# A change to a kernel

A Trainium2 kernel in Tile. Each change is traced through the code before it is run; then its result is given, and at the end why.

## The inputs

From the reference program:

~~~python
D_MODEL = 1024
BATCH = 1
SEQ = 256
DEPTH = 2
GRID_W = 64
CTX_LEN = 256
N_MIXERS = 2
CHUNK = 128
D_FF = 2816
FFN_RES = 0.5
NORM_EPS = 1e-6
N_MOD = 9
M_HEADS = 8
M_DK = D_MODEL // 16
M_DV = D_MODEL // M_HEADS
M_QK = M_HEADS * M_DK
M_V = M_HEADS * M_DV
CONV_W = 5
M_IN = 2 * M_QK + 2 * M_V + 4 * M_HEADS
M_INIT = -1e30
R_HEADS = 4
R_DK = D_MODEL // R_HEADS
R_DV = 2 * R_DK
R_QK = R_HEADS * R_DK
R_V = R_HEADS * R_DV
R_IN = 2 * R_QK + 2 * R_V
ROPE_BASE = 10000.0
N_A = (DEPTH + 1) // 2
N_B = DEPTH // 2
kernel_name = "hybrid_mlstm_retention_macaron_dit"
F32 = jnp.float32
_drawn_inputs = setup_inputs
def setup_inputs(seed: int = 0) -> dict:
    key = jax.random.key(seed)
    ks = jax.random.split(key, 20)
    nrm = lambda k, shape, s: jax.random.normal(k, shape, F32) * s
    x = nrm(ks[0], (BATCH, SEQ, D_MODEL), 1.0)
    c = nrm(ks[1], (BATCH, D_MODEL), 1.0)
    ctx = nrm(ks[2], (BATCH, CTX_LEN, D_MODEL), 1.0)
    c_ctx = nrm(ks[3], (D_MODEL,), 1.0)
    mod_w = nrm(ks[4], (DEPTH, D_MODEL, N_MOD * D_MODEL), 0.5 * D_MODEL ** -0.5)
    mod_b = nrm(ks[5], (DEPTH, N_MOD * D_MODEL), 0.01)
    norm_g = 1.0 + nrm(ks[6], (DEPTH, 3, D_MODEL), 0.01)
    ffn_w13 = nrm(ks[7], (DEPTH, 2, D_MODEL, 2 * D_FF), D_MODEL ** -0.5)
    ffn_w2 = nrm(ks[8], (DEPTH, 2, D_FF, D_MODEL), D_FF ** -0.5)
    m_w_in = nrm(ks[9], (N_A, D_MODEL, M_IN), D_MODEL ** -0.5)
    f_bias = jnp.linspace(3.0, 6.0, M_HEADS, dtype=F32)
    zero_h = jnp.zeros((M_HEADS,), F32)
    m_gate_b = jnp.concatenate([zero_h, f_bias, zero_h, f_bias]) + nrm(ks[10], (N_A, 4 * M_HEADS), 0.1)
    m_conv_w = nrm(ks[11], (N_A, CONV_W, 2 * M_QK), CONV_W ** -0.5)
    m_norm_g = 1.0 + nrm(ks[12], (N_A, M_V), 0.01)
    m_w_out = nrm(ks[13], (N_A, M_V, D_MODEL), M_V ** -0.5)
    r_w_in = nrm(ks[14], (N_B, D_MODEL, R_IN), D_MODEL ** -0.5)
    decay0 = jnp.log(jnp.exp2(5.0 + jnp.arange(R_HEADS, dtype=F32)) - 1.0)
    r_decay = decay0 + nrm(ks[15], (N_B, 2, R_HEADS), 0.05)
    r_norm_g = 1.0 + nrm(ks[16], (N_B, R_V), 0.01)
    r_w_out = nrm(ks[17], (N_B, R_V, D_MODEL), R_V ** -0.5)
    final_g = 1.0 + nrm(ks[18], (D_MODEL,), 0.01)
    return {"x": x, "c": c, "ctx": ctx, "c_ctx": c_ctx, "mod_w": mod_w, "mod_b": mod_b,
            "norm_g": norm_g, "ffn_w13": ffn_w13, "ffn_w2": ffn_w2, "m_w_in": m_w_in,
            "m_gate_b": m_gate_b, "m_conv_w": m_conv_w, "m_norm_g": m_norm_g, "m_w_out": m_w_out,
            "r_w_in": r_w_in, "r_decay": r_decay, "r_norm_g": r_norm_g, "r_w_out": r_w_out,
            "final_g": final_g}
def setup_inputs(seed=0):
    import zlib
    import numpy as np
    out = dict(_drawn_inputs(seed))
    spreads = {}
    factors = {'mod_b': 3.616, 'norm_g': 8.0, 'm_norm_g': 8.0, 'r_norm_g': 8.0, 'final_g': 5.807}
    for name, (base, spread) in spreads.items():
        noise = np.random.default_rng([zlib.crc32(name.encode()), seed]).standard_normal(out[name].shape)
        drawn = base * np.exp(spread * noise) if base else spread * noise
        out[name] = __import__('jax').numpy.asarray(drawn.astype(out[name].dtype))
    for name, factor in factors.items():
        out[name] = (out[name] * factor).astype(out[name].dtype)
    return out
~~~

## The kernel

This version passes the check below. Parts that the changes do not touch are left out, as marked.

~~~python
from contextlib import ExitStack
import numpy as np
import concourse.bacc as bacc
import concourse.bass as bass
import concourse.tile as tile
from concourse import mybir
from concourse.bass_utils import run_bass_kernel_spmd
F32 = mybir.dt.float32
F32R = mybir.dt.float32r
AF = mybir.ActivationFunctionType
ALU = mybir.AluOpType
AX = mybir.AxisListType
PSUM = bass.MemoryType.PSUM
DM = 1024
KT = 8
DFF = 2816
NT = 512
EPS = 1e-6
NEG = -1e30
def shape_consts():
    i = np.arange(128)
    s, t = i[:, None], i[None, :]
# ... lines 23 to 36 left out
    row, col = (tok // 64).astype(np.float32), (tok % 64).astype(np.float32)
# ... lines 38 to 40 left out
def kernel(**inputs):
    A = {k: np.asarray(v) for k, v in inputs.items()}
# ... lines 43 to 66 left out
    dr = {k: nc.dram_tensor(k, v.shape, F32, kind="ExternalInput").ap() for k, v in arrays.items()}
    out = nc.dram_tensor("out", (256, 1024), F32, kind="ExternalOutput").ap()
# ... lines 69 to 72 left out
def build(nc, tc, dr, out):
    V, S, G, TE = nc.vector, nc.scalar, nc.gpsimd, nc.tensor
    es = ExitStack()
    def pool(name, bufs=1, st=es, **k):
        return st.enter_context(tc.tile_pool(name=name, bufs=bufs, **k))
# ... lines 78 to 86 left out
    def bankA():
        return psA.tile([128, 512], F32, name="A", tag="A")
    def bankY():
        return psY.tile([128, 512], F32, name="Y", tag="Y")
    def t2k(dtype=F32, n=512):
        return tmp.tile([128, 520], dtype, name="t", tag="t")[:, :n]
    def in_order():
        return tc.manual_schedule(engines={mybir.EngineType.PE})
    def seg(s):
        return slice(s * 256, s * 256 + 256)
    V.memset(fill.tile([128, 24], F32, name="fill"), 0.0)
    ident = const.tile([128, 128], F32, name="ident")
    nc.gpsimd.dma_start(out=ident, in_=dr["c1"][:, 0:128])
    cst = const.tile([128, 258], F32, name="cst")
    nc.gpsimd.dma_start(out=cst, in_=dr["c1"][:, 128:386])
    up, low = cst[:, 0:128], cst[:, 128:256]
    ones = const.tile([128, 128], F32, name="ones")
    V.memset(ones, 1.0)
    mhalf = const.tile([128, 16], F32, name="mhalf")
    V.memset(mhalf, -0.5)
    VT = const.tile([128, 256], F32, name="VT")
    XT = const.tile([128, KT, NT], F32, name="XT")
    xh = const.tile([128, KT, NT], F32R, name="xh")
    xl = const.tile([128, KT, NT], F32R, name="xl")
    MD = [const.tile([128, 2, 72], F32, name=f"MD{l}") for l in range(2)]
    GP = [const.tile([128, 2, 3, 8], F32, name=f"GP{l}") for l in range(2)]
    GT = [const.tile([128, 2, 3, 8], F32, name=f"GT{l}") for l in range(2)]
    SC = const.tile([128, 32], F32, name="SC")[:, :16]
    NG = VT[:, 16:64]
    FG = VT[:, 64:72]
    CW = VT[:, 72:112]
    MB = VT[:, 112:256]
    def split2(src, hi, lo):
        S.activation(out=hi, in_=src, func=AF.Copy)
        return V.tensor_tensor(out=lo, in0=src, in1=hi.bitcast(F32), op=ALU.subtract)
    def mm3(ps, l, r, first, last):
        TE.matmul(ps, l[0], r[0], start=first, stop=False)
        TE.matmul(ps, l[0], r[1], start=False, stop=False)
        return TE.matmul(ps, l[1], r[0], start=False, stop=last)
    def rstd_of(ms, n, scale):
        a = small.tile([128, 16], F32, name="rsa")[:, :n]
        V.tensor_scalar(out=a, in0=ms, scalar1=scale, scalar2=EPS, op0=ALU.mult, op1=ALU.add)
        b = small.tile([128, 16], F32, name="rsb")[:, :n]
        G.tensor_tensor(out=b, in0=a, in1=mhalf[:, :n], op=ALU.pow)
        return b
    def norm_tile(N, s, k):
        src = XT[:, k, seg(s)]
        keep = k in (0, 6, 7)
        sq = nrm.tile([128, 256], F32, name="nacc" if keep else "nsq", bufs=4 if keep else 2)
        S.activation(out=sq, in_=src, func=AF.Square)
        if keep:
            N.setdefault(s, []).append(sq)
        else:
            G.tensor_tensor(out=N[s][0], in0=N[s][0], in1=sq, op=ALU.add)
    def norm_rstd(N, s, ps):
        for t in range(2):
            for i, a in enumerate(N[s]):
                TE.matmul(ps[:, 256 + t:257 + t], a[:, t * 128:(t + 1) * 128], ones[:, 0:1],
                          start=(i == 0), stop=(i == len(N[s]) - 1))
        return rstd_of(ps[:, 256:258], 2, 1.0 / DM)
    def norm_bcast(r, ps):
        for t in range(2):
            TE.matmul(ps[:, t * 128:(t + 1) * 128], r[:, t:t + 1].to_broadcast([128, 128]), ident,
                      start=True, stop=True)
        return ps[:, 0:256]
# ... lines 152 to 165 left out
    def norm_seg(N, s, l, j):
        ps = bankA() if s == 0 else bankY()
        norm_apply(s, l, j, norm_bcast(norm_rstd(N, s, ps), ps))
    def accum(k, ps, gate, s):
        V.scalar_tensor_tensor(out=XT[:, k, seg(s)], in0=ps, scalar=gate[:, s, k:k + 1], in1=XT[:, k, seg(s)],
                               op0=ALU.mult, op1=ALU.add)
    def mods_finish(l, ns, ws):
        for n in ns[::2]:
            j, e = n // 6, n // 2 % 3
            for w in ws:
                m = MD[l][:, w, n * 4:n * 4 + 8]
                if e == 1:
                    V.scalar_tensor_tensor(out=GP[l][:, w, j], in0=m, scalar=1.0,
                                           in1=NG[:, (l * 3 + j) * 8:(l * 3 + j) * 8 + 8], op0=ALU.add, op1=ALU.mult)
                if e == 2:
                    V.tensor_scalar(out=GT[l][:, w, j], in0=m, scalar1=(1.0 if j == 1 else 0.5), scalar2=None,
                                    op0=ALU.mult)
    def mod_pieces(groups, mp):
        pieces = [(l, g, f) for l, g in groups for f in range(g[0] * 4, g[-1] * 4 + 4)]
        raw = {}
        def need(l, f):
            return (1,) if l == 1 and f >= 40 else (0, 1)
        def load(i):
            l, g, f = pieces[i]
            raw[i] = mp["r"].tile([128, DM], F32, name="mr", tag="mr")
            nc.sync.dma_start(out=raw[i], in_=dr["mod_t"][l, f * 128:(f + 1) * 128, :])
        def add(i):
            l, g, f = pieces[i]
            for q in range(i, min(i + 3, len(pieces))):
                if q not in raw:
                    load(q)
            for w in need(l, f):
                V.tensor_tensor_reduce(out=mp["j"], in0=raw[i], in1=mp["c"][:, w], scale=1.0,
                                       scalar=MB[:, l * 72 + f:l * 72 + f + 1], op0=ALU.mult, op1=ALU.add,
                                       accum_out=MD[l][:, w, f:f + 1])
            if f == g[-1] * 4 + 3:
                for n in g[::2]:
                    mods_finish(l, (n,), need(l, n * 4))
        def piece(i):
            def fn(W):
                with tc.issue_after(state["lo"].ins):
                    add(i)
            return (fn, None, None)
        return [piece(i) for i in range(len(pieces))]
    def spread(res, extra, marks):
        mixed, done = [], 0
        for i, r in enumerate(res):
            mixed.append(r)
            want = 0
            for (i0, n0), (i1, n1) in zip(marks, marks[1:]):
                if i + 1 > i0:
                    want = n0 + (n1 - n0) * (min(i + 1, i1) - i0) // (i1 - i0)
            mixed.extend(extra[done:want])
            done = max(done, want)
        return mixed
    def ffn(l, which, segs, groups, on_tile, on_seg, first="seg"):
# ... lines 222 to 226 left out
        P = {}
# ... lines 228 to 231 left out
        def start(W):
            if groups:
# ... lines 234 to 236 left out
                else:
                    mp["c"] = mc = pool("mc", 1, st).tile([128, 2, DM], F32, name="mc")
                    mp["j"] = pool("mj", 1, st).tile([128, DM], mybir.dt.bfloat16, name="mj")
# ... lines 240 to 242 left out
            if shift:
                G.memset(pool("gf", 1, st).tile([128, shift], F32, name="gf"), 0.0)
# ... lines 245 to 249 left out
        for d0, nd in parts:
            for p in range(d0, d0 + nd, 2):
                sv = {}
                for ab in range(2):
# ... lines 254 to 272 left out
                    def done(p=p, ab=ab, sv=sv):
                        ps = sv["ps", ab]
                        for m in range(2):
                            if ab == 0:
                                sv[m] = P["s"].tile([128, 512], F32, name="s", tag="s")
                                S.activation(out=sv[m][:, a:z], in_=ps[m][:, a:z], func=AF.Silu)
                            else:
                                g = P["s"].tile([128, 512], F32, name="s", tag="s")
                                V.tensor_tensor(out=g[:, a:z], in0=sv[m][:, a:z], in1=ps[m][:, a:z], op=ALU.mult)
                                gh = P["g"].tile([128, 512], F32R, name="gh", tag="gh")
                                gl = P["g"].tile([128, 512], F32R, name="gl", tag="gl")
                                split2(g[:, a:z], gh[:, a:z], gl[:, a:z])
                                gs[p + m] = (gh, gl)
                    def fn(W, half=half, done=done, by_seg=p == 0 and first == "seg" and len(segs) > 1):
                        half(W, 0)
                        if not by_seg:
                            half(W, 1)
                        done()
                    if first == "k" and p == 0:
                        def fn0(W, ab=ab, sv=sv):
                            sv["ps", ab] = U["ps", ab] = {m: bankA() for m in range(2)}
                            first_products[ab](W)
# ... lines 295 to 302 left out
            for mg in range(2):
                Y = {}
# ... lines 305 to 311 left out
                    def products(W, Y, b, e, k0, nk, first, stop, done, Wm=None):
                        for h0 in range(0, nk, 2):
                            for m in range(4):
                                for k in range(h0, h0 + 2):
                                    i = mm3(Y[m][:, b:e], [W(i, k)[:, m * 128:(m + 1) * 128] for i in range(2)],
                                            [x[:, b:e] for x in gs[k0 + k]], first and k == 0, stop and k == nk - 1)
                                if stop and h0 + 2 == nk:
                                    done(m)
                            if h0 == 0 and Wm:
                                Wm.mid()
                        return i
                    def fn(W, k0=k0, nk=nk, mg=mg, Y=Y, f=f, last=last, fin=fin, stop=stop):
                        if f:
                            Y.update({m: bankY() for m in range(4)})
                        def done(m):
                            for s in segs:
                                accum(mg * 4 + m, Y[m][:, seg(s)], GT[l][:, :, j], s)
                                if fin and last:
                                    on_tile(s, mg * 4 + m)
                        products(W, Y, a, z, k0, nk, f, stop, done, W)
                        if last and fin and mg == 1:
                            on_seg(segs[0])
                    def fn0(W, k0=k0, nk=nk, Y=Y):
                        Y.update({m: bankA() for m in range(4)})
                        Y["W"] = W, k0, nk
                        products(W, Y, 0, 256, k0, nk, True, False, None, W)
                    def fn1(W, k0=k0, nk=nk, Y=Y):
                        W0, k00, nk0 = Y["W"]
                        def done(s):
                            def fn(m):
                                accum(4 + m, Y[m][:, seg(s)], GT[l][:, :, j], s)
                                on_tile(s, 4 + m)
                            return fn
# ... lines 345 to 368 left out
        S.activation(out=z, in_=src, func=AF.Abs)
        S.activation(out=z, in_=z, func=AF.Exp, scale=-1.0)
        V.tensor_scalar(out=w, in0=z, scalar1=2.0, scalar2=None, op0=ALU.add)
        V.reciprocal(out=w, in_=w)
        V.tensor_tensor(out=w, in0=w, in1=z, op=ALU.mult)
        V.tensor_tensor(out=q, in0=w, in1=w, op=ALU.mult)
        V.tensor_scalar(out=z, in0=q, scalar1=1.0 / 15, scalar2=1.0 / 13, op0=ALU.mult, op1=ALU.add)
# ... lines 376 to 378 left out
        V.tensor_tensor(out=z, in0=z, in1=w, op=ALU.mult)
        V.tensor_scalar(out=m, in0=src, scalar1=0.0, scalar2=None, op0=ALU.min)
        V.scalar_tensor_tensor(out=dst, in0=z, scalar=-2.0, in1=m, op0=ALU.mult, op1=ALU.add)
    def token_major(W, Y, tt, kh):
        for h0 in (0, 2):
            for t in tt:
                for k in (h0, h0 + 1):
                    kk = kh * 4 + k
                    mm3(Y[t], [z[:, kk, t * 128:(t + 1) * 128] for z in (xh, xl)], (W(0, k), W(1, k)),
                        kk == 0, kk == 7)
            if h0 == 0:
                W.mid()
    def mlstm(on_tile, on_seg):
# ... lines 392 to 394 left out
        X = {}
        def start(W):
# ... lines 397 to 401 left out
            X["gb"] = p.tile([32, 1], F32, name="gb")
            nc.gpsimd.dma_start(out=X["gb"], in_=dr["m_gb"])
            X["q"] = p.tile([128, 4, NT], F32, name="q")
            X["k"] = p.tile([128, 4, NT], F32, name="k")
# ... lines 406 to 408 left out
            wgh = X["p2"].tile([128, KT, 128], F32R, name="b4", tag="b4")
            wgl = X["p2"].tile([128, KT, 128], F32R, name="b4", tag="b4")
# ... lines 411 to 415 left out
        def qk(u):
            src = win[:, u * 256:(u + 1) * 256].rearrange("(k p) c -> p k c", p=128)
            def fn(W):
                pp = {m: bankA() for m in range(2)}
                for b, e in ([(0, 256), (256, 512)] if u == 0 else [(0, 512)]):
                    for hf in range(2):
# ... lines 422 to 428 left out
                for m in range(2):
# ... lines 430 to 432 left out
                    G.memset(pad[:, :, 258:260], 0.0)
                    S.activation(out=pad[:, :, 2:258], in_=pp[m].rearrange("p (s t) -> p s t", s=2), func=AF.Copy)
                    cv = t2k()
                    cs = cv.rearrange("p (s t) -> p s t", s=2)
                    V.tensor_scalar(out=cs, in0=pad[:, :, 0:256], scalar1=CW[:, c:c + 1], scalar2=None, op0=ALU.mult)
                    for w in range(1, 5):
                        V.scalar_tensor_tensor(out=cs, in0=pad[:, :, w:w + 256], scalar=CW[:, w * 8 + c:w * 8 + c + 1],
                                               in1=cs, op0=ALU.mult, op1=ALU.add)
                    S.activation(out=X["q" if c < 4 else "k"][:, c % 4, :], in_=cv, func=AF.Silu)
            return (fn, src, "k")
        def vo(u):
            Y = {}
            r = []
            for kh in range(2):
                src = win[kh * 512:(kh + 1) * 512, 1024 + u * 512:1024 + (u + 1) * 512].rearrange(
                    "(k p) c -> p k c", p=128)
                def fn(W, kh=kh):
                    if kh == 0:
                        for t in range(4):
                            Y[t] = bankY()
                        if u < 2:
                            X["v"][u] = X["p"].tile([128, 4, 4, 129], F32, name=f"v{u}")
                            G.memset(X["v"][u][:, :, :, 128:129], 1.0)
                        else:
                            X["so"][u - 2] = X["p"].tile([128, 4, 512], F32, name=f"so{u}")
                            ng = X["p"].tile([128, 512], F32, name="ng", tag="ng")
# ... lines 459 to 463 left out
                    for t in range(4):
                        if kh == 1:
                            if u < 2:
                                S.activation(out=X["v"][u][:, t, :, 0:128],
                                             in_=Y[t].rearrange("p (h e) -> p h e", h=4), func=AF.Copy)
                            else:
                                so = X["so"][u - 2][:, t, :]
                                S.activation(out=so, in_=Y[t], func=AF.Tanh, scale=0.5)
                                V.scalar_tensor_tensor(out=so, in0=so, scalar=1.0, in1=X["ng"],
                                                       op0=ALU.add, op1=ALU.mult)
                r.append((fn, src, "k"))
            return r
        def wout(hh, u):
            src = dr["m_out"][hh * 512:(hh + 1) * 512, u * 512:(u + 1) * 512].rearrange("(k p) c -> p k c", p=128)
            def products(W, Y, u, b, e, done, Wm=None):
                for h0 in (0, 2):
                    for m in range(4):
                        for k in (h0, h0 + 1):
                            kk = hh * 4 + k
                            i = mm3(Y[m][:, b:e], [W(i, k)[:, m * 128:(m + 1) * 128] for i in range(2)],
                                    (xh[:, kk, b:e], xl[:, kk, b:e]), k == 0, k == 3)
                        if h0:
                            done(u, m, Y[m])
                    if h0 == 0 and Wm:
                        Wm.mid()
                return i
            def done(ss):
                def fn(u, m, y):
                    for s in ss:
                        accum(u * 4 + m, y[:, seg(s)], GT[0][:, :, 1], s)
                        if hh == 1:
                            on_tile(s, u * 4 + m)
                return fn
            def fn(W):
                products(W, {m: bankY() for m in range(4)}, u, 0, 512, done((0, 1)), W)
            def fn0(W):
                X["W"] = W
                products(W, {m: bankA() for m in range(4)}, 0, 0, 256, done((0,)), W)
            def fn1(W):
                W0 = X["W"]
                i = products(W, {m: bankA() for m in range(4)}, 1, 0, 256, done((0,)))
                on_seg(0)
                with tc.issue_after(i.ins):
                    products(W0, {m: bankY() for m in range(4)}, 0, 256, 512, done((1,)))
                    W.mid()
                    products(W, {m: bankY() for m in range(4)}, 1, 256, 512, done((1,)))
                on_seg(1)
            return ((fn, src, "k") if hh == 0 else (fn0, src, "k") if u == 0 else (fn1, src, "k2"))
        def part(f, *a):
            return (lambda W: f(X, *a), None, None)
        res += [qk(0), part(gates), qk(2)] + vo(0) + [qk(1), qk(3)]
        v1, v2, v3 = vo(1), vo(2), vo(3)
        def chain(*f):
            def fn(W):
                with in_order():
                    for g in f[:-1]:
                        g[0](None)
                    f[-1][0](W)
            return (fn,) + f[-1][1:]
        res += [part(ktok, 0), part(states, 0), part(intra, 0, 0)] + v1 + [part(intra, 1, 0)] + v2
        res += [part(ktok, 1)] + v3[:1] + [part(states, 1)] + v3[1:]
        res += [part(fin, 0, 0), part(intra, 0, 1), part(fin, 1, 0), wout(0, 0), chain(part(intra, 1, 1), wout(0, 1)), part(fin, 0, 1),
                part(fin, 1, 1), wout(1, 0), wout(1, 1)]
        res.append((lambda W: st.close(), None, None))
        return res
    def gates(X):
        p = X["p"]
        ps = bankY()
# ... lines 532 to 535 left out
        S.activation(out=gr[:32], in_=ps[:32], func=AF.Identity, bias=X["gb"])
        gb = bankA()
        ps = gb[:, 0:128]
        for t in range(4):
            TE.transpose(ps[:, t * 32:(t + 1) * 32], gr[:32, t * 128:(t + 1) * 128], ident[:32, :32])
        pv = ps.rearrange("p (s c d g) -> p d s g c", s=2, c=2, d=2)
        gt = t2k(n=128)
# ... lines 543 to 547 left out
        lf = p.tile([128, 64], F32, name="lf")
        logsig(lf, fr, 64)
        ps = gb[:, 128:256]
        TE.matmul(ps[:, 0:32], up, lf[:, 0:32], start=True, stop=True)
        TE.matmul(ps[:, 32:64], low, lf[:, 32:64], start=True, stop=True)
        TE.matmul(ps[0:1, 64:128], ones[:, 0:1], lf, start=True, stop=True)
        b = p.tile([128, 64], F32, name="b")
        V.tensor_copy(out=b, in_=ps[:, 0:64])
        bl = p.tile([1, 64], F32, name="bl")
        V.tensor_copy(out=bl, in_=ps[0:1, 64:128])
        a = p.tile([128, 64], F32, name="a")
        V.tensor_tensor(out=a, in0=ig, in1=b, op=ALU.subtract)
        ps = gb[:, 256:448]
        TE.transpose(ps[:64, 0:128], a, ident)
        cmt = t2k()
        cm = [cmt[:64, 0:256], cmt[:64, 256:512]]
        G.memset(cmt[:64], -3e38)
        V.tensor_copy(out=cm[0][:, 64:192], in_=ps[:64, 0:128])
        al = p.tile([64, 1], F32, name="al")
        V.reduce_max(out=al, in_=cm[0][:, 64:192], axis=AX.X)
        TE.matmul(ps[0:1, 128:192], al, ident[:64, :64], start=True, stop=True)
        alr = p.tile([1, 64], F32, name="alr")
        V.tensor_copy(out=alr, in_=ps[0:1, 128:192])
        i = 0
        for d in (1, 2, 4, 8, 16, 32, 64):
            V.tensor_tensor(out=cm[1 - i][0:32, 64:192], in0=cm[i][0:32, 64:192], in1=cm[i][0:32, 64 - d:192 - d],
                            op=ALU.max)
            V.tensor_tensor(out=cm[1 - i][32:64, 64:192], in0=cm[i][32:64, 64:192], in1=cm[i][32:64, 64 + d:192 + d],
                            op=ALU.max)
            i = 1 - i
        cmax = cm[i][:, 64:192]
        rows = p.tile([1, 2, 64], F32, name="rows")
        mp, ml = (rows[:, i].rearrange("p (d s h c) -> p d s c h", d=2, s=2, h=8) for i in range(2))
        blv, alv = (z.rearrange("p (d s h c) -> p d s c h", d=2, s=2, h=8) for z in (bl, alr))
        for d in range(2):
            order = [(n // 2, (n % 2) ^ d) for n in range(4)]
            V.memset(mp[:, d, 0, d], NEG)
            for n, (s, c) in enumerate(order):
                V.tensor_tensor(out=ml[:, d, s, c], in0=mp[:, d, s, c], in1=alv[:, d, s, c], op=ALU.max)
                if n < 3:
                    s2, c2 = order[n + 1]
                    V.tensor_tensor(out=mp[:, d, s2, c2], in0=blv[:, d, s, c], in1=ml[:, d, s, c], op=ALU.add)
        ps = gb[:, 0:129]
        TE.matmul(ps[:, 0:128], ones[0:1, :], rows.rearrange("p a r -> p (a r)"), start=True, stop=True)
        TE.matmul(ps[:64, 128:129], rows[:, 0, :], ones[0:1, 0:1], start=True, stop=True)
        mm = p.tile([128, 128], F32, name="mm")
        V.tensor_copy(out=mm, in_=ps[:, 0:128])
        mpc = p.tile([64, 1], F32, name="mpc")
        V.tensor_copy(out=mpc, in_=ps[:64, 128:129])
        nw = t2k(n=256)[:64].rearrange("p (a t) -> p a t", a=2)
        nm = nw[:, 0]
        V.tensor_scalar(out=nm, in0=cmax, scalar1=mpc, scalar2=-1.0, op0=ALU.max, op1=ALU.mult)
        S.activation(out=nw[:, 1], in_=nm, func=AF.Exp, bias=mpc)
        nwd = [X["dr"].tile([64, 128], F32, name=f"nwd{i}") for i in range(2)]
        for i in range(2):
            nc.gpsimd.dma_start(out=nwd[i], in_=nw[:, i])
        ws = p.tile([128, 64], F32, name="ws")
        V.tensor_tensor(out=ws, in0=a, in1=mm[:, 64:128], op=ALU.subtract)
        S.activation(out=ws, in_=ws, func=AF.Exp)
        wp = p.tile([128, 64], F32, name="wp")
        V.tensor_tensor(out=wp, in0=mm[:, 0:64], in1=mm[:, 64:128], op=ALU.subtract)
        S.activation(out=wp, in_=wp, func=AF.Exp)
        ps = gb[:, 256:320]
        TE.transpose(ps[:, 0:64], nm, ident[:64, :64])
        em = p.tile([128, 64], F32, name="em")
        V.tensor_tensor(out=em, in0=ps[:, 0:64], in1=b, op=ALU.subtract)
        S.activation(out=em, in_=em, func=AF.Exp)
        X.update(a=a, nwd=nwd, ws=ws, wp=wp, em=em)
    def ktok(X, hh):
        kt = X["p"].tile([128, 4, 256], F32, name="kt", tag="kt")
        for tt in range(2):
            ps = bankA()
            for t in range(2):
                for m in range(2):
                    TE.transpose(ps[:, (t * 2 + m) * 128:(t * 2 + m + 1) * 128],
                                 X["k"][:, hh * 2 + m, (tt * 2 + t) * 128:(tt * 2 + t + 1) * 128], ident)
            S.activation(out=kt[:, tt * 2:tt * 2 + 2, :].rearrange("p t c -> p (t c)"), in_=ps, func=AF.Copy)
        X["kt"] = kt
    def states(X, hh):
        kt, v = X["kt"], X["v"][hh]
        for n in range(3):
            for d in range(2):
                s, c = n // 2, (n % 2) ^ d
                t = s * 2 + c
                r0 = d * 32 + s * 16 + hh * 8
                kw = t2k(n=256)
                wsv = X["ws"][:, r0:r0 + 8].rearrange("p (h c) -> p c h", c=2)[:, c]
                V.tensor_tensor(out=kw.rearrange("p (h e) -> p h e", h=4),
                                in0=kt[:, t].rearrange("p (h e) -> p h e", h=4),
                                in1=wsv.unsqueeze(2).to_broadcast([128, 4, 64]), op=ALU.mult)
                C = X["p"].tile([128, 2, 129], F32, name=f"C{d}{n}", tag=f"C{d}{n}")
                ps = bankA()[:, :258].rearrange("p (i e) -> p i e", i=2)
                for h in range(4):
                    o = (h % 2) * 64
                    TE.matmul(ps[o:o + 64, h // 2, :], kw[:, h * 64:(h + 1) * 64], v[:, t, h, :], start=True, stop=True)
                if n == 0:
                    V.tensor_copy(out=C, in_=ps)
                else:
                    for h in range(4):
                        o = (h % 2) * 64
                        r = r0 + h * 2 + c
                        V.scalar_tensor_tensor(out=C[o:o + 64, h // 2, :], in0=X["C", d, n - 1][o:o + 64, h // 2, :],
                                               scalar=X["wp"][o:o + 64, r:r + 1], in1=ps[o:o + 64, h // 2, :],
                                               op0=ALU.mult, op1=ALU.add)
                X["C", d, n] = C
    def intra(X, s, hh):
        q, k, v = X["q"], X["k"], X["v"][hh]
        ti = [slice(s * 256 + c * 128, s * 256 + c * 128 + 128) for c in range(2)]
        sb = []
        for g in range(2):
            ps = bankA()
            o = g * 64
            for i in range(2):
                for c in range(2):
                    x = (i * 2 + c) * 128
                    TE.matmul(ps[:, x:x + 128], k[o:o + 64, hh * 2 + i, ti[c]], q[o:o + 64, hh * 2 + i, ti[c]],
                              start=True, stop=True)
            sb.append(ps.rearrange("p (i t) -> p i t", i=2))
        hs = X["p2"].tile([128, 2, 4, 128], F32, name="hs", tag="hs")
        X["hs"][s, hh] = hs
        for d in range(2):
            r0 = d * 32 + s * 16 + hh * 8
            E = X["p2"].tile([128, 8, 128], F32, name="b4", tag="b4")
            nc.gpsimd.dma_start(out=E, in_=X["nwd"][0][r0:r0 + 8].partition_broadcast(128))
            WI = t2k().rearrange("p (i t) -> p i t", i=2)
            for g in range(2):
                nc.gpsimd.dma_start(
                    out=WI[g * 64:g * 64 + 64],
                    in_=X["nwd"][1][r0:r0 + 8].rearrange("(i g c) t -> g i (c t)", g=2, c=2)[g].partition_broadcast(64))
            sg = 1 - 2 * d
            G.affine_select(out=E, in_=E, pattern=[[0, 8], [sg, 128]], base=0, channel_multiplier=-sg,
                            compare_op=ALU.is_ge, fill=NEG)
            for x in range(8):
                S.activation(out=E[:, x], in_=E[:, x], func=AF.Exp, bias=X["a"][:, r0 + x:r0 + x + 1])
            Ev = E.rearrange("p (i g c) t -> p g i (c t)", i=2, g=2)
            for g in range(2):
                V.scalar_tensor_tensor(out=Ev[:, g], in0=sb[g], scalar=0.125, in1=Ev[:, g], op0=ALU.mult, op1=ALU.mult)
            V.scalar_tensor_tensor(out=WI, in0=q[:, hh * 2:hh * 2 + 2, seg(s)], scalar=0.125, in1=WI,
                                   op0=ALU.mult, op1=ALU.mult)
            emv = X["em"][:, r0:r0 + 8].rearrange("p (i g c) -> p g c i", i=2, g=2)
            for c in range(2):
                n = s * 2 + (c ^ d)
                hv = hs[:, c].rearrange("p (i g) e -> p g i e", g=2)
                for g in range(2):
                    o = g * 64
                    ps = bankA()[:, :258].rearrange("p (i e) -> p i e", i=2)
                    with in_order():
                        for i in range(2):
                            TE.matmul(ps[:, i, :], E[:, i * 4 + g * 2 + c], v[:, s * 2 + c, 2 * i + g, :],
                                      start=True, stop=(n == 0))
                            if n:
                                TE.matmul(ps[:, i, :], WI[o:o + 64, i, c * 128:c * 128 + 128], X["C", d, n - 1][o:o + 64, i],
                                          start=False, stop=True)
                    dn = small.tile([128, 2], F32, name="dn")
                    S.activation(out=dn, in_=ps[:, :, 128], func=AF.Abs)
                    V.tensor_tensor(out=dn, in0=dn, in1=emv[:, g, c], op=ALU.max)
                    V.reciprocal(out=dn, in_=dn)
                    hg = hv[:, g]
                    for i in range(2):
                        if d == 0:
                            S.activation(out=hg[:, i, :], in_=ps[:, i, 0:128], func=AF.Copy, scale=dn[:, i:i + 1])
                        else:
                            V.scalar_tensor_tensor(out=hg[:, i, :], in0=ps[:, i, 0:128], scalar=dn[:, i:i + 1],
                                                   in1=hg[:, i, :], op0=ALU.mult, op1=ALU.add)
    def fin(X, s, hh):
        hs = X["hs"][s, hh]
        hx = hs.rearrange("p c h e -> p (c h) e")
        bs = small.tile([128, 8, 6], F32, name="bst")
        mv = small.tile([128, 8, 2], F32, name="bmv")
        for h in range(8):
            V.bn_stats(out=bs[:, h, :], in_=hx[:, h, :])
            V.bn_aggr(out=mv[:, h, :], in_=bs[:, h, :])
        r = rstd_of(mv[:, :, 1], 8, 1.0)
        nb = small.tile([128, 8], F32, name="nb")
        V.scalar_tensor_tensor(out=nb, in0=mv[:, :, 0], scalar=-1.0, in1=r, op0=ALU.mult, op1=ALU.mult)
        for h in range(8):
            if h % 2:
                V.tensor_scalar(out=hx[:, h, :], in0=hx[:, h, :], scalar1=r[:, h:h + 1], scalar2=nb[:, h:h + 1],
                                op0=ALU.mult, op1=ALU.add)
            else:
                S.activation(out=hx[:, h, :], in_=hx[:, h, :], func=AF.Identity, scale=r[:, h:h + 1],
                             bias=nb[:, h:h + 1])
        for c in range(2):
            t = s * 2 + c
            hf = hs[:, c].rearrange("p h e -> p (h e)")
            G.tensor_tensor(out=hf, in0=hf, in1=X["so"][hh][:, t, :], op=ALU.mult)
            ps = bankA()
            for h in range(4):
                TE.transpose(ps[:, h * 128:(h + 1) * 128], hs[:, c, h, :], ident)
            pv = ps.rearrange("p (h t) -> p h t", h=4)
            tk = slice(t * 128, (t + 1) * 128)
            split2(pv, xh[:, hh * 4:hh * 4 + 4, tk], xl[:, hh * 4:hh * 4 + 4, tk])
    def retention(on_tile, on_seg):
        win = dr["r_in"]
        st = ExitStack()
        res = []
        X = {}
        def start(W):
            X["p"] = p = pool("rx", 1, st)
            X["p2"] = pool("rx2", 2, st)
            tb = p.tile([128, 2048], F32, name="tb")
# ... lines 749 to 752 left out
            dec = p.tile([128, 8], F32, name="dec")
            nc.sync.dma_start(out=dec, in_=dr["r_dec"].to_broadcast([128, 8]))
            lg = p.tile([128, 8], F32, name="lg")
            logsig(lg, dec, 8)
            nl = p.tile([128, 8], F32, name="nl")
            V.tensor_scalar(out=nl[:, 0:4], in0=lg[:, 0:4], scalar1=-128.0, scalar2=None, op0=ALU.mult)
            V.tensor_scalar(out=nl[:, 4:8], in0=lg[:, 4:8], scalar1=128.0, scalar2=None, op0=ALU.mult)
            X["lg"], X["nl"] = lg, nl
        res.append((start, None, None))
        def pair(name, shape):
            return [X["p"].tile(shape, F32R, name=name + z, tag=name + z) for z in "hl"]
        def rope(hl, pe, po):
            r = t2k()
            dst = r.rearrange("p (e t) -> p e t", e=2)
            t = [t2k(n=256) for _ in range(2)]
            V.tensor_tensor(out=t[0], in0=pe, in1=X["cos"], op=ALU.mult)
            V.tensor_tensor(out=t[1], in0=po, in1=X["sin"], op=ALU.mult)
            G.tensor_tensor(out=dst[:, 0, :], in0=t[0], in1=t[1], op=ALU.subtract)
            t = [t2k(n=256) for _ in range(2)]
            V.tensor_tensor(out=t[0], in0=pe, in1=X["sin"], op=ALU.mult)
            V.tensor_tensor(out=t[1], in0=po, in1=X["cos"], op=ALU.mult)
            G.tensor_tensor(out=dst[:, 1, :], in0=t[0], in1=t[1], op=ALU.add)
            split2(dst, *hl)
        def proj_k(h):
            X[h] = H = {}
            def fn(W):
                H["k"] = pair("k", [128, 2, NT])
                pp = [bankA() for _ in range(2)]
                for b, z in ([(0, 256), (256, 512)] if h == 0 else [(0, 512)]):
                    for hf in range(2):
# ... lines 783 to 793 left out
        def proj_q(h):
            H = X[h]
            def fn(W):
                H["q"] = pair("q", [128, 2, 256])
                pp = [bankA() for _ in range(2)]
                for hf in range(2):
                    for e in range(2):
                        for k in range(hf * 4, hf * 4 + 4):
                            mm3(pp[e][:, 0:256], [W(i, k)[:, e, :] for i in range(2)],
                                (xh[:, k, 256:512], xl[:, k, 256:512]), k == 0, k == KT - 1)
                    if hf == 0:
                        W.mid()
                rope(H["q"], pp[0][:, 0:256], pp[1][:, 0:256])
            return (fn, win[:, h * 256:(h + 1) * 256].rearrange("(k p) c -> p k c", p=128), "eo")
        def proj_vg(h, vg):
            H = X[h]
            c0, tt = ((2048, (0, 1, 2, 3)), (4096, (2, 3)))[vg]
            Y = {}
            r = []
            for kh in range(2):
                src = win[kh * 512:(kh + 1) * 512, c0 + h * 512:c0 + (h + 1) * 512].rearrange("(k p) c -> p k c", p=128)
                def fn(W, kh=kh):
                    if kh == 0:
                        if vg == 0:
                            H["v"] = pair("v", [128, 4, 512])
                        else:
                            H["g"] = X["p2"].tile([128, 2, 512], F32, name="g", tag="g")
                            H["ng"] = X["p2"].tile([128, 512], F32, name="ng", tag="ng")
# ... lines 822 to 826 left out
                    for t in tt:
                        if kh == 1:
                            if vg == 0:
                                split2(Y[t], *(z[:, t, :] for z in H["v"]))
                            else:
                                g = H["g"][:, t - 2, :]
                                S.activation(out=g, in_=Y[t], func=AF.Silu)
                                G.tensor_tensor(out=g, in0=g, in1=H["ng"], op=ALU.mult)
                r.append((fn, src, "k"))
            return r
        def decay(h):
            def fn(W):
                D = X["p"].tile([128, 4, 256], F32, name="D", tag="D")
                lg0, lg1 = X["lg"][:, h:h + 1], X["lg"][:, 4 + h:5 + h]
                for i in range(2):
                    t = t2k(n=256)
                    kw0 = dict(bias=X["nl"][:, h:h + 1]) if i else {}
                    kw1 = dict(bias=X["nl"][:, 4 + h:5 + h]) if i else {}
                    S.activation(out=D[:, i, :], in_=X["a0"], func=AF.Exp, scale=lg0, **kw0)
                    S.activation(out=t, in_=X["b0"], func=AF.Exp, scale=lg1, **kw1)
                    G.tensor_tensor(out=D[:, i, :], in0=D[:, i, :], in1=t, op=ALU.add)
                dx = D[:, 2:4, :].rearrange("p a t -> p (a t)")
                t = t2k()
                S.activation(out=dx, in_=X["pos"], func=AF.Exp, scale=lg0)
                S.activation(out=t, in_=X["neg"], func=AF.Exp, scale=lg1)
                G.tensor_tensor(out=dx, in0=dx, in1=t, op=ALU.mult)
                for i in range(2):
                    z = D[:, 2 + i, i * 128:(i + 1) * 128]
                    G.tensor_tensor(out=z, in0=z, in1=ident, op=ALU.add)
                X[h]["D"] = D
            return (fn, None, None)
        def scores(h):
            def fn(W):
                H = X[h]
                q, k, D = H["q"], H["k"], H["D"]
                H["P"] = pair("P", [128, 4, 256])
                for b in range(2):
                    ps = bankA()
                    with in_order():
                        for i in range(2):
                            s_ = slice((b * 2 + i) * 128, (b * 2 + i + 1) * 128)
# ... lines 868 to 876 left out
        def values(h):
            def fn(W):
                H = X[h]
                H["y"] = {}
                for t in range(2):
# ... lines 882 to 885 left out
                    bs = small.tile([128, 6], F32, name="rst")
                    mv = small.tile([128, 2], F32, name="rmv")
# ... lines 888 to 890 left out
                    y = X["p2"].tile([128, 512], F32, name="y", tag="y")
# ... lines 892 to 895 left out
        def turn(h):
            def fn(W):
                H = X[h]
                yh = X["p2"].tile([128, 4, 256], F32R, name="yh", tag="yh")
                yl = X["p2"].tile([128, 4, 256], F32R, name="yl", tag="yl")
                for t in range(2):
                    ps = bankA()
                    for m in range(4):
                        X["last"] = TE.transpose(ps[:, m * 128:(m + 1) * 128], H["y"][t][:, m * 128:(m + 1) * 128], ident)
                    pv = ps.rearrange("p (m t) -> p m t", m=4)
                    split2(pv, yh[:, :, t * 128:(t + 1) * 128], yl[:, :, t * 128:(t + 1) * 128])
                H["yT"] = (yh, yl)
            return (fn, None, None)
        def outp(h):
            r = []
            for u in range(2):
                src = dr["r_out"][h * 512:(h + 1) * 512, u * 512:(u + 1) * 512].rearrange("(k p) c -> p k c", p=128)
                def fn(W, u=u):
                    yh, yl = X[h]["yT"]
                    ps = {m: bankA()[:, :256] for m in range(4)}
                    for h0 in (0, 2):
                        for m in range(4):
# ... lines 918 to 926 left out
                    if h == 3 and u == 1:
                        on_seg(1)
                r.append((fn, src, "k"))
            return r
        def behind(step):
            def fn(W):
                with tc.issue_after(X["last"].ins):
                    step[0](W)
            return (fn,) + step[1:]
        for h in range(4):
            res += [proj_k(h), decay(h), proj_q(h)]
            if h:
                res.append(turn(h - 1))
            v = proj_vg(h, 0)
            g = proj_vg(h, 1)
# ... lines 942 to 952 left out
    U = {}
    def mod_load(k):
        U["w", k] = w = U["pw"].tile([128, 2, DM], F32, name="w", tag="w")
        nc.sync.dma_start(out=w[:, 1], in_=dr["mod_t"][0, k * 128:(k + 1) * 128, :])
        nc.sync.dma_start(out=w[:, 0], in_=dr["mod_s"][k])
    def first_load(n, h):
        src = steps[wsteps[n]][1]
        if h == 0:
            raw[n] = raws.tile([128, 2048], F32, name="raw", tag="raw")
        nc.sync.dma_start(out=raw[n][:, h * 1024:(h + 1) * 1024].rearrange("p (a b) -> p a b", a=4),
                          in_=src[:, h * 4:h * 4 + 4])
    def scale_sums(k):
        U["m", k] = ps = bankY()[:, :2]
        for c in range(KT):
            TE.matmul(ps, U["w", k][:, 0, c * 128:(c + 1) * 128], SC.rearrange("p (w k) -> p k w", w=2)[:, c],
                      start=(c == 0), stop=(c == KT - 1))
    def shift_sum(k, s):
        V.tensor_tensor_reduce(out=U["mj"], in0=U["w", k][:, 1], in1=U["mc"][:, s], scale=1.0, scalar=MB[:, k:k + 1],
                               op0=ALU.mult, op1=ALU.add, accum_out=MD[0][:, s, k:k + 1])
    def scaled(k):
        V.tensor_scalar(out=MD[0][:, :, 8 + k], in0=U["m", k], scalar1=MB[:, 8 + k:9 + k], scalar2=None, op0=ALU.add)
        V.tensor_scalar(out=GP[0][:, :, 0, k], in0=MD[0][:, :, 8 + k], scalar1=1.0, scalar2=NG[:, k:k + 1],
                        op0=ALU.add, op1=ALU.mult)
    def shifted(k):
        t = U["t"][k]
        for s in range(2):
            S.activation(out=t[:, seg(s)], in_=t[:, seg(s)], func=AF.Identity, scale=GP[0][:, s, 0, k:k + 1],
                         bias=MD[0][:, s, k:k + 1])
        U["hi", k] = S.activation(out=xh[:, k, :], in_=t, func=AF.Copy)
    def low_part(k):
        U["lo", k] = V.tensor_tensor(out=xl[:, k, :], in0=U["t"][k], in1=xh[:, k, :].bitcast(F32), op=ALU.subtract)
    def first_k(ab, k):
        for m in range(2):
            mm3(U["ps", ab][m], [U["W", ab](i, k)[:, m * 128:(m + 1) * 128] for i in range(2)],
                (xh[:, k, :], xl[:, k, :]), k == 0, k == KT - 1)
    def first_stage():
# ... lines 989 to 991 left out
        U["mc"] = mc = pc.tile([128, 2, DM], F32, name="mc")
        U["mj"] = pc.tile([128, DM], mybir.dt.bfloat16, name="mj")
        row = raws.tile([128, 2048], F32, name="raw", tag="raw")[0:1]
# ... lines 995 to 1011 left out
        def silu(i):
            S.activation(out=mc[:, i // 2, i % 2 * 512:i % 2 * 512 + 512], in_=bk[i], func=AF.Silu)
        silu(0)
        S.activation(out=SC, in_=VT[:, 0:16], func=AF.Silu)
        acc = p.tile([128, NT], F32, name="acc")
# ... lines 1017 to 1023 left out
        ps = bankY()
# ... lines 1025 to 1030 left out
        ps = bankY()
# ... lines 1032 to 1034 left out
        U["t"] = [p.tile([128, NT], F32, name=f"x{k}") for k in range(KT)]
        V.tensor_tensor(out=U["t"][0], in0=XT[:, 0, :], in1=ps, op=ALU.mult)
        split(0, 0)
        shifted(0)
        bc = p.tile([128, NT], F32, name="bc")
        S.activation(out=bc, in_=ps, func=AF.Copy)
        low_part(0)
        V.tensor_tensor(out=U["t"][1], in0=XT[:, 1, :], in1=ps, op=ALU.mult)
# ... lines 1043 to 1072 left out
    def first_a(W):
        U["W", 0] = W
    def first_b(W):
        U["W", 1] = W
        E = mybir.EngineType
        with tc.manual_schedule(engines={E.PE, E.Activation, E.DVE, E.Pool, E.SP}):
            first_stage()
    first_products = (first_a, first_b)
    def tail_tile(s, k):
        norm_tile(N6, s, k)
        y = t2k(n=256)
        V.tensor_scalar(out=y, in0=XT[:, k, 256:512], scalar1=FG[:, k:k + 1], scalar2=None, op0=ALU.mult)
        for t in range(2):
            if k % 4 == 0:
                U["o", t, k // 4] = bankA()
            TE.transpose(U["o", t, k // 4][:, (k % 4) * 128:(k % 4 + 1) * 128], y[:, t * 128:(t + 1) * 128], ident)
    def tail_seg(s):
        r = norm_rstd(N6, 1, bankY())
        for t in range(2):
            o = tmp.tile([128, 520], F32, name="t", tag="t")[:, :512], tmp.tile([128, 520], F32, name="t", tag="t")[:, :512]
            for h in range(2):
                if h:
                    V.tensor_scalar(out=o[h], in0=U["o", t, h], scalar1=r[:, t:t + 1], scalar2=None, op0=ALU.mult)
                else:
                    S.activation(out=o[h], in_=U["o", t, h], func=AF.Copy, scale=r[:, t:t + 1])
                nc.sync.dma_start(out=out[t * 128:(t + 1) * 128, h * 512:(h + 1) * 512], in_=o[h])
    def into(N, l, j):
        return (lambda s, k: norm_tile(N, s, k)), (lambda s: norm_seg(N, s, l, j))
    both = (0, 1)
# ... lines 1102 to 1112 left out
    AHEAD = 3
    def load(n):
        _, src, mode = steps[wsteps[n]]
        a, b = src.shape[1], src.shape[2]
        r = raws.tile([128, 2048], F32, name="raw", tag="raw")
        nc.sync.dma_start(out=r[:, :a * b].rearrange("p (a b) -> p a b", a=a), in_=src)
        raw[n] = r
    def split(n, half):
        _, src, mode = steps[wsteps[n]]
# ... lines 1122 to 1125 left out
        hi = wsp.tile([128, 1024], F32R, name="wh", tag="wh")[:, :na * b]
        lo = wsp.tile([128, 1024], F32R, name="wl", tag="wl")[:, :na * b]
# ... lines 1128 to 1142 left out
    def split_to(h):
        while state["split"] < len(todo) and 2 * todo[state["split"]][0] + todo[state["split"]][1] < h:
            if todo[state["split"]][0] >= state["loaded"]:
                break
            split(*todo[state["split"]])
            state["split"] += 1
    class Unit:
        def __init__(self, n, src):
            self.n, self.per = n, 1024 // src.shape[2]
        def __call__(self, z, k):
            return halves[self.n, k // self.per][z][:, k % self.per]
        def mid(self):
            split_to(2 * self.n + 4)
    for i, (fn, src, mode) in enumerate(steps):
# ... lines 1157 to 1175 left out
~~~

## The check

Each version is built for the chip and then run in the instruction-level simulator with its race detector on. The run must end, and the outputs must be finite and agree with the reference within bounds. A version can fail by a data race, a semaphore race, a deadlock, NaN or inf, wrong values, a read of memory that it has not written, or a refusal by the build. The simulator fills memory that was never written with NaN and refuses most reads of bytes that still belong to an earlier tile. Tile gives a tile its slot at its first write; tiles of one tag take their slots in the order in which the code first writes them, while other ready work may be reordered; a deadlock over slots is found when the kernel is built. The race detector takes semaphore waits and drains, with what follows from them, as order. Queue order serves between TensorE's matmuls and transposes, except in the row-tile case below; on another engine it does not order a compute instruction's write after an earlier compute instruction's read, whatever the distance. It also counts as data races, when nothing orders them, two engines on one PSUM bank and 32-partition quadrant, reads included; two matmuls from different row tiles of one tiling mode into one bank and quadrant; and two Pool instructions in which different Q7 cores both read or both write the same 16 partitions, the cores being counted from each operand's start partition. A wait on an engine's compute instruction covers its earlier compute instructions. Most reads of SBUF or PSUM bytes last written under another tensor's name are refused, padding included.

## Change 1, to the kernel above

~~~diff
--- before.py
+++ after.py
@@ -653,16 +653,15 @@
     def intra(X, s, hh):
         q, k, v = X["q"], X["k"], X["v"][hh]
         ti = [slice(s * 256 + c * 128, s * 256 + c * 128 + 128) for c in range(2)]
-        sb = []
-        for g in range(2):
-            ps = bankA()
-            o = g * 64
+        sb = [bankA() for _ in range(2)]
+        with in_order():
             for i in range(2):
                 for c in range(2):
-                    x = (i * 2 + c) * 128
-                    TE.matmul(ps[:, x:x + 128], k[o:o + 64, hh * 2 + i, ti[c]], q[o:o + 64, hh * 2 + i, ti[c]],
-                              start=True, stop=True)
-            sb.append(ps.rearrange("p (i t) -> p i t", i=2))
+                    for g in range(2):
+                        x, o = (i * 2 + c) * 128, g * 64
+                        TE.matmul(sb[g][:, x:x + 128], k[o:o + 64, hh * 2 + i, ti[c]], q[o:o + 64, hh * 2 + i, ti[c]],
+                                  start=True, stop=True)
+        sb = [ps.rearrange("p (i t) -> p i t", i=2) for ps in sb]
         hs = X["p2"].tile([128, 2, 4, 128], F32, name="hs", tag="hs")
         X["hs"][s, hh] = hs
         for d in range(2):
@@ -684,31 +683,32 @@
                 V.scalar_tensor_tensor(out=Ev[:, g], in0=sb[g], scalar=0.125, in1=Ev[:, g], op0=ALU.mult, op1=ALU.mult)
             V.scalar_tensor_tensor(out=WI, in0=q[:, hh * 2:hh * 2 + 2, seg(s)], scalar=0.125, in1=WI,
                                    op0=ALU.mult, op1=ALU.mult)
-            emv = X["em"][:, r0:r0 + 8].rearrange("p (i g c) -> p g c i", i=2, g=2)
+            emv = X["em"][:, r0:r0 + 8].rearrange("p (i g c) -> p i c g", i=2, g=2)
             for c in range(2):
                 n = s * 2 + (c ^ d)
-                hv = hs[:, c].rearrange("p (i g) e -> p g i e", g=2)
-                for g in range(2):
-                    o = g * 64
-                    ps = bankA()[:, :258].rearrange("p (i e) -> p i e", i=2)
-                    with in_order():
-                        for i in range(2):
-                            TE.matmul(ps[:, i, :], E[:, i * 4 + g * 2 + c], v[:, s * 2 + c, 2 * i + g, :],
-                                      start=True, stop=(n == 0))
-                            if n:
-                                TE.matmul(ps[:, i, :], WI[o:o + 64, i, c * 128:c * 128 + 128], X["C", d, n - 1][o:o + 64, i],
-                                          start=False, stop=True)
+                pb = [bankA()[:, :258].rearrange("p (g e) -> p g e", g=2) for _ in range(2)]
+                with in_order():
+                    for i in range(2):
+                        for g in range(2):
+                            TE.matmul(pb[i][:, g, :], E[:, i * 4 + g * 2 + c], v[:, s * 2 + c, 2 * i + g, :],
+                                      start=(g == 0 or n == 0), stop=(n == 0))
+                    for i in range(2 * (n > 0)):
+                        for g in range(2):
+                            o = g * 64
+                            TE.matmul(pb[i][:, g, :], WI[o:o + 64, i, c * 128:c * 128 + 128], X["C", d, n - 1][o:o + 64, i],
+                                      start=False, stop=(g == 1))
+                for i in range(2):
                     dn = small.tile([128, 2], F32, name="dn")
-                    S.activation(out=dn, in_=ps[:, :, 128], func=AF.Abs)
-                    V.tensor_tensor(out=dn, in0=dn, in1=emv[:, g, c], op=ALU.max)
+                    S.activation(out=dn, in_=pb[i][:, :, 128], func=AF.Abs)
+                    V.tensor_tensor(out=dn, in0=dn, in1=emv[:, i, c], op=ALU.max)
                     V.reciprocal(out=dn, in_=dn)
-                    hg = hv[:, g]
-                    for i in range(2):
+                    hg = hs[:, c, 2 * i:2 * i + 2]
+                    for g in range(2):
                         if d == 0:
-                            S.activation(out=hg[:, i, :], in_=ps[:, i, 0:128], func=AF.Copy, scale=dn[:, i:i + 1])
+                            S.activation(out=hg[:, g, :], in_=pb[i][:, g, 0:128], func=AF.Copy, scale=dn[:, g:g + 1])
                         else:
-                            V.scalar_tensor_tensor(out=hg[:, i, :], in0=ps[:, i, 0:128], scalar=dn[:, i:i + 1],
-                                                   in1=hg[:, i, :], op0=ALU.mult, op1=ALU.add)
+                            V.scalar_tensor_tensor(out=hg[:, g, :], in0=pb[i][:, g, 0:128], scalar=dn[:, g:g + 1],
+                                                   in1=hg[:, g, :], op0=ALU.mult, op1=ALU.add)
     def fin(X, s, hh):
         hs = X["hs"][s, hh]
         hx = hs.rearrange("p c h e -> p (c h) e")
~~~

### Trace

1. The hunks in order.
- Hunk 1: the score matmuls of `intra` now take both `bankA()` tiles first and run under `in_order()` with `g` innermost. Same operands `k[o:o+64]`, `q[o:o+64]`, same outputs `sb[g][:, x:x+128]`.
- Hunk 2a: `emv` is viewed as `p i c g` instead of `p g c i`; `hv` is dropped.
- Hunk 2b: per `c`, two tag "A" banks `pb[i]`, viewed `[128, 2, 129]` with `g` on the middle axis. Before, a bank belonged to one `g` and held both `i`. All E·v matmuls come first with `start=(g == 0 or n == 0)`, then the WI·C matmuls with `start=False, stop=(g == 1)`.
- Hunk 2c: `dn`, `emv[:, i, c]` and `hg = hs[:, c, 2*i:2*i+2]` are re-indexed per `i`.

2. Score matmuls. Operands for g=0 start at partition 0 with 64 partitions; for g=1 at partition 64 with 64 partitions. The Trainium skill, "TensorE: Matmul & The Clock Gate", states that a matmul's row tile follows the start partition of its SBUF operands, so these are row tiles 0 and 64. Issue order: (i0,c0,g0) to `sb[0][:, 0:128]`, (i0,c0,g1) to `sb[1][:, 0:128]`, (i0,c1,g0) to `sb[0][:, 128:256]`, and last (i1,c1,g1) to `sb[1][:, 384:512]`. Do two row tiles meet in one bank? `sb[g]` is indexed by the same `g` that sets `o`, and the two tiles are live together, so each has its own bank. Row tile 0 writes only `sb[0]`, row tile 64 only `sb[1]`. Each matmul is `start=True, stop=True` into its own 128 columns, and nothing accumulates there, so the cleared bits cost nothing. All 512 columns of both banks are written before `in0=sb[g]` reads them.

3. Slots of tag "A". Both `sb` banks stay live until the `Ev[:, g]` products of d=1. During d=0, `pb[0]` and `pb[1]` are live as well. When n>0 the in-order TensorE sequence writes `pb[1]` (E·v, i=1) before it finishes `pb[0]` (WI·C, i=0), so `pb[0]` cannot be released first: four slots at once, against three before. The `psA` pool is left out. The printed `fn0` of `wout` runs `products` over `{m: bankA() for m in range(4)}` with `h0` outermost, so all four groups are open at once in the written order, and the tag likely has at least four slots. In `chain(part(intra, 1, 1), wout(0, 1))` the `wout` side uses `bankY()`. The next `c` waits for `pb` releases whose readers on ScalarE and VectorE depend only on matmuls already issued. No slot cycle forms from these lines.

4. Values of n. `n = s*2 + (c ^ d)`. For s=0: d=0 gives n=0 (c=0), 1 (c=1); d=1 gives n=1, 0. For s=1: d=0 gives 2, 3; d=1 gives 3, 2. `X["C", d, n-1]` is read for n-1 in 0..2, which `states` writes with `range(3)`. The first call in `res` is `intra(0, 0)`, so the first trip with n>0 is s=0, hh=0, d=0, c=1.

5. Written-bits. The Trainium skill, "PSUM — Partial Sum Buffer", states that a first matmul clears the bits of the whole bank on the quadrants it writes, and that a matmul without that flag overwrites where the bit is clear and adds where it is set.
- n=0: all four E·v matmuls have `start=True, stop=True`; `range(2 * (n > 0))` is empty. The g=1 start clears the bits of g=0's columns, the data stays, and nothing is added later.
- n=1, bank `pb[0]`: g=0 with start clears the bank on all four quadrants (M=128) and writes columns 0:129. g=1 without start finds 129:258 clear and overwrites. WI·C for g=0 adds to 0:129, for g=1 adds to 129:258.
Does a second start spoil an open group? For n>0 only `g == 0` starts, once per bank, and it is the first matmul there. The sums are right if the writes do not collide. 258 fp32 is 1032 bytes, inside one bank. Whether the builder accepts column group 0:129 without a `stop=True` is not shown; the same page says the last flag has no hardware effect.

6. Indices. Head = 2i+g throughout. `E[:, i*4 + g*2 + c]`, `v[:, s*2+c, 2*i+g, :]`, `WI[o:o+64, i, ...]` and `C[o:o+64, i]` are as before. `emv[:, i, c]` is `[128, 2]` over g, column r0 + 4i + 2g + c, matching `dn` from `pb[i][:, :, 128]` over g. For i=1, c=1: columns r0+5 and r0+7, the values the old `emv[:, g, c]` gave at i=1. `hg[:, g]` is `hs[:, c, 2i+g]`, the element the old `hv[:, g][:, i]` named. d=0 writes all 2×4 heads before d=1 reads them. Engines and operand spaces are unchanged, one PSUM tensor input per VectorE instruction, and Tile orders the ScalarE and VectorE readers of a bank.

7. Row tiles of the WI·C matmuls. `WI[o:o+64, ...]` and `C[o:o+64, i]` have 64 partitions starting at `o = g*64`: row tile 0 for g=0, row tile 64 for g=1, the same tiling mode (K=64, M=128). Before, `ps = bankA()` stood inside `for g`, so each bank received WI·C writes from one row tile only. Now, on trip s=0, d=0, c=1, n=1, TensorE issues:
- WI[0:64, 0, 128:256]·C[0:64, 0] to `pb[0]` columns 0:129, partitions 0..127;
- WI[64:128, 0, 128:256]·C[64:128, 0] to `pb[0]` columns 129:258, partitions 0..127;
- the same pair for i=1 into `pb[1]`.
The first two are neighbours on TensorE, from different row tiles, in one bank and all four quadrants. Is anything between them? `in_order()` is `tc.manual_schedule` on PE, which fixes queue order. The check states that queue order does not serve across row tiles. The columns are disjoint, so no data dependency links them; Tile gives two TensorE instructions queue order only. No other engine reads `pb[0]` between them: the `Abs` follows the block. The PSUM page states that different row tiles cannot use one bank at once, that software must synchronize them, and that such writes were measured to raise the collision error. This pair is unordered on every schedule, and it recurs on every trip with n>0.

8. Remaining places. The E·v matmuls have K=128, the full-array mode, as in the earlier mix with K=64 writes; they are not a second row tile of the 64-row mode. No DMA, memset or SBUF tile is added or removed; `dn` is allocated twice per `c` as before.

9. Weighing. Steps 2 to 6 close: scores keep one bank per row tile, four slots likely exist, bits and indices are consistent. An objection to the start/stop pattern is possible but not supported by printed lines. The fault in step 7 is certain whatever the schedule. The forecast is a reported PSUM bank conflict between the g=0 and g=1 WI·C matmuls into `pb[0]`, first in `intra(0, 0)` at d=0, c=1.

Verdict before the run: it fails with a data race (chance of passing: 5 in 100).

### Result

The version failed with a data race.

~~~text
PsumBankConflict: PSUM bank conflict (core 0): PE WRITE(A_3815) and the earlier PE WRITE(A_3815) both use PSUM bank 0, partitions 0-31, and nothing orders them: the earlier instruction is PE instruction #2237 and engine PE is only synchronized with PE instructions through #2226. PSUM collision: two Tensor Engine matmuls from different row tiles (stationary operands at SBUF partitions 0 and 64, tiling mode 64x128) write the same PSUM bank quadrant (partitions 0-127 and 0-127) without ordering. The PE array runs different row tiles of one tiling mode concurrently; on trn2 this is NRT error 1004 (PSUM_COLLISION) at 4 or more fp32 columns per matmul and silently wrong sums at 1-2 columns.
Prior Instruction I-3823 :  PE Matmult wait:S[DMASW1_49]>=32 out=[dt.float32@A_3815_set:[[512, 128], [1, 129]]] in=[dt.float32@C00_3697_set:[[258, 64], [1, 129]], dt.float32@t_3777_set+128:[[520, 64], [1, 128]]] start_tensor_calc=False stop_tensor_calc=False tile_size=(64, 128) tile_position=(0, 0)  update:S[PE_49]++1
Current Instruction I-3824 :  PE Matmult wait:S[DMASW2_49]>=32 out=[dt.float32@A_3815_set+129:[[512, 128], [1, 129]]] in=[dt.float32@C00_3697_set+16512:[[258, 64], [1, 129]], dt.float32@t_3777_set+33408:[[520, 64], [1, 128]]] start_tensor_calc=False stop_tensor_calc=True tile_size=(64, 128) tile_position=(64, 0)  update:S[PE_49]++1
~~~

## Trying a fix

Step 7 of the trace found this fault. A_3815 is `pb[0]`: I-3823 is the g=0 WI·C write of columns 0:129 from row tile 0, and I-3824 the g=1 write of columns 129:258 from row tile 64. The repair must give each row tile its own bank.

~~~diff
--- before.py
+++ after.py
@@ -684,30 +684,30 @@
             V.scalar_tensor_tensor(out=WI, in0=q[:, hh * 2:hh * 2 + 2, seg(s)], scalar=0.125, in1=WI,
                                    op0=ALU.mult, op1=ALU.mult)
-            emv = X["em"][:, r0:r0 + 8].rearrange("p (i g c) -> p i c g", i=2, g=2)
+            emv = X["em"][:, r0:r0 + 8].rearrange("p (i g c) -> p g c i", i=2, g=2)
             for c in range(2):
                 n = s * 2 + (c ^ d)
-                pb = [bankA()[:, :258].rearrange("p (g e) -> p g e", g=2) for _ in range(2)]
+                pb = [bankA()[:, :258].rearrange("p (i e) -> p i e", i=2) for _ in range(2)]
                 with in_order():
                     for i in range(2):
                         for g in range(2):
-                            TE.matmul(pb[i][:, g, :], E[:, i * 4 + g * 2 + c], v[:, s * 2 + c, 2 * i + g, :],
-                                      start=(g == 0 or n == 0), stop=(n == 0))
+                            TE.matmul(pb[g][:, i, :], E[:, i * 4 + g * 2 + c], v[:, s * 2 + c, 2 * i + g, :],
+                                      start=(i == 0 or n == 0), stop=(n == 0))
                     for i in range(2 * (n > 0)):
                         for g in range(2):
                             o = g * 64
-                            TE.matmul(pb[i][:, g, :], WI[o:o + 64, i, c * 128:c * 128 + 128], X["C", d, n - 1][o:o + 64, i],
-                                      start=False, stop=(g == 1))
-                for i in range(2):
+                            TE.matmul(pb[g][:, i, :], WI[o:o + 64, i, c * 128:c * 128 + 128], X["C", d, n - 1][o:o + 64, i],
+                                      start=False, stop=(i == 1))
+                for g in range(2):
                     dn = small.tile([128, 2], F32, name="dn")
-                    S.activation(out=dn, in_=pb[i][:, :, 128], func=AF.Abs)
-                    V.tensor_tensor(out=dn, in0=dn, in1=emv[:, i, c], op=ALU.max)
+                    S.activation(out=dn, in_=pb[g][:, :, 128], func=AF.Abs)
+                    V.tensor_tensor(out=dn, in0=dn, in1=emv[:, g, c], op=ALU.max)
                     V.reciprocal(out=dn, in_=dn)
-                    hg = hs[:, c, 2 * i:2 * i + 2]
-                    for g in range(2):
+                    hg = hs[:, c].rearrange("p (i g) e -> p g i e", g=2)[:, g]
+                    for i in range(2):
                         if d == 0:
-                            S.activation(out=hg[:, g, :], in_=pb[i][:, g, 0:128], func=AF.Copy, scale=dn[:, g:g + 1])
+                            S.activation(out=hg[:, i, :], in_=pb[g][:, i, 0:128], func=AF.Copy, scale=dn[:, i:i + 1])
                         else:
-                            V.scalar_tensor_tensor(out=hg[:, g, :], in0=pb[i][:, g, 0:128], scalar=dn[:, g:g + 1],
-                                                   in1=hg[:, g, :], op0=ALU.mult, op1=ALU.add)
+                            V.scalar_tensor_tensor(out=hg[:, i, :], in0=pb[g][:, i, 0:128], scalar=dn[:, i:i + 1],
+                                                   in1=hg[:, i, :], op0=ALU.mult, op1=ALU.add)
     def fin(X, s, hh):
         hs = X["hs"][s, hh]
~~~

The WI·C matmuls of row tile 0 now write only `pb[0]` and those of row tile 64 only `pb[1]`, while the grouped order with `g` innermost stays. For n>0 the i=0 product alone starts each bank, so i=1 overwrites clear bits and both WI·C products add. Readers use the matching `emv` and `hs` views. For n=0 both banks now finish late, but the four slots are those n>0 already needed. The remaining doubt is a later rule on the stop flags or a hidden second fault; both look unlikely. Chance of passing: 90 in 100.

The patched version passed the check.

The run confirms the patch under the check's race detector and value comparison; the patched version was not run on a chip. It cures the fault: each `pb` bank now receives WI·C writes from one row tile, with no wait added. A bank per row tile is one repair and not the only one, as the try's "must" says: a semaphore wait that orders the two writes would also meet the rule. It gives up the change's bank per `i` and returns to a bank per `g`, but keeps the grouped matmul order. The score matmuls already had a bank per row tile.

## Why change 1 failed

The rule that decides the case stands in the message and in the Trainium skill, "PSUM — Partial Sum Buffer": different row tiles of one tiling mode may not write one bank and quadrant at once, and software must order them. Before the change, `ps = bankA()` inside `for g` kept the 64-partition matmuls of one row tile in each PSUM tile. A chip would be harmed too: 129 columns is in the range measured to raise error 1004 (not run for this kernel).

The trace in hindsight. Step 7 decided it, and the message bears out its pair, its trip and its columns.

Step 3 inferred four "A" slots from `fn0` of `wout`, with `psA` left out. The version built, and the patched version, which also holds `sb` and `pb` together, passed. Step 5's doubt about a group without `stop=True` is settled for the builder and simulator: the failing version was built with `stop_tensor_calc=False` on the first of the two writes, and the patched version passes with the same pattern as `stop=(i == 1)`. The index checks of step 6 for the per-`i` layout were not run to a result. No second fault showed.

To carry over. When a change regroups matmul outputs among PSUM tiles, check for each bank and quadrant that its matmuls of one row-tiled mode, such as the 64-partition ones here, all take operands from one start partition, or that a wait or an explicit drain orders those from different row tiles. Disjoint columns and TensorE queue order do not separate two row tiles of one tiling mode in one bank and quadrant.
